# Tail of the second feed-forward block: the last two output rows' plain down products moved to the end in column halves, with sum slots and the final norm rearranged to match

A Trainium2 kernel in Tile, reviewed for correctness before it was run.

## The reference

~~~python
import math
import jax, jax.numpy as jnp
from jax import lax
import numpy as np
D_MODEL = 1024
BATCH = 1
SEQ = 512
DEPTH = 1
HEAD_DIM = 64
N_DIFF_HEADS = (D_MODEL // 2) // (2 * HEAD_DIM)
N_DIL_HEADS = (D_MODEL // 2) // HEAD_DIM
DIFF_WIDTH = N_DIFF_HEADS * 2 * HEAD_DIM
DIL_WIDTH = N_DIL_HEADS * HEAD_DIM
MIX_WIDTH = DIFF_WIDTH + DIL_WIDTH
D_FF = 256 * ((8 * D_MODEL // 3 + 255) // 256)
DILATED_CONFIGS = ((128, 1), (512, 4), (2048, 16))
NUM_BUCKETS = 32
MAX_DISTANCE = 2048
N_BIAS_COLS = 2 * N_DIFF_HEADS + N_DIL_HEADS
Q_BLOCK = 128
EPS = 1e-6
kernel_name = 'hybrid_diffattn_dilated_macaron'
def rmsnorm(x, g):
    x32 = x.astype(jnp.float32)
    y = x32 * lax.rsqrt(jnp.mean(x32 * x32, axis=-1, keepdims=True) + EPS)
    return (y * g.astype(jnp.float32)).astype(x.dtype)
def swiglu(x, w_gate, w_up, w_down):
    return (jax.nn.silu(x @ w_gate) * (x @ w_up)) @ w_down
def t5_bucket(dist):
    n = jnp.maximum(dist, 0)
    max_exact = NUM_BUCKETS // 2
    nf = jnp.maximum(n, 1).astype(jnp.float32)
    large = max_exact + (jnp.log(nf / max_exact) / math.log(MAX_DISTANCE / max_exact)
                         * (NUM_BUCKETS - max_exact)).astype(jnp.int32)
    large = jnp.minimum(large, NUM_BUCKETS - 1)
    return jnp.where(n < max_exact, n, large)
def lambda_init(layer):
    return 0.8 - 0.6 * math.exp(-0.3 * layer)
def diff_attention(q, k, v, lam, bias_table):
    B, H, _, S, Dh = q.shape
    nb = S // Q_BLOCK
    scale = Dh ** -0.5
    k_pos = jnp.arange(S)
    q_blocks = q.reshape(B, H, 2, nb, Q_BLOCK, Dh).transpose(3, 0, 1, 2, 4, 5)
    v32 = v.astype(jnp.float32)
    table = bias_table.astype(jnp.float32)
    def one_block(args):
        q_blk, start = args
        s = jnp.einsum('bhmqd,bhmkd->bhmqk', q_blk, k).astype(jnp.float32) * scale
        dist = (start + jnp.arange(Q_BLOCK))[:, None] - k_pos[None, :]
        bias = table[t5_bucket(dist)].transpose(2, 0, 1).reshape(H, 2, Q_BLOCK, S)
        s = jnp.where(dist >= 0, s + bias, -jnp.inf)
        p = jax.nn.softmax(s, axis=-1)
        a = p[:, :, 0] - lam * p[:, :, 1]
        return jnp.einsum('bhqk,bhkd->bhqd', a, v32)
    out = lax.map(one_block, (q_blocks, jnp.arange(nb) * Q_BLOCK))
    return out.transpose(1, 2, 0, 3, 4).reshape(B, H, S, 2 * Dh)
def dilated_branch(q, k, v, window, dil, bias_table):
    B, H, S, Dh = q.shape
    W = window // dil
    Ld = S // dil
    nb = -(-Ld // W)
    Lp = nb * W
    scale = Dh ** -0.5
    def regroup(t):
        t = t.reshape(B, H, Ld, dil, Dh).transpose(0, 1, 3, 2, 4)
        t = jnp.pad(t, ((0, 0), (0, 0), (0, 0), (0, Lp - Ld), (0, 0)))
        return t.reshape(B, H, dil, nb, W, Dh)
    def with_prev(t):
        prev = jnp.pad(t, ((0, 0), (0, 0), (0, 0), (1, 0), (0, 0), (0, 0)))[:, :, :, :nb]
        return jnp.concatenate([prev, t], axis=4)
    qg = regroup(q)
    kw = with_prev(regroup(k))
    vw = with_prev(regroup(v))
    s = jnp.einsum('bhrnqd,bhrnkd->bhrnqk', qg, kw).astype(jnp.float32) * scale
    a_idx = jnp.arange(W)[:, None]
    c_idx = jnp.arange(2 * W)[None, :]
    dist = a_idx + W - c_idx
    key_idx = jnp.arange(nb)[:, None, None] * W - W + c_idx[None]
    valid = ((dist >= 0) & (dist <= W))[None] & (key_idx >= 0)
    bias = bias_table.astype(jnp.float32)[t5_bucket(dist * dil)].transpose(2, 0, 1)
    s = jnp.where(valid, s + bias[None, :, None, None], -jnp.inf)
    m = jnp.max(s, axis=-1)
    e = jnp.exp(s - m[..., None])
    l = jnp.sum(e, axis=-1)
    o = jnp.einsum('bhrnqk,bhrnkd->bhrnqd', e, vw.astype(jnp.float32)) / l[..., None]
    def restore(t):
        tail = t.shape[5:]
        t = t.reshape((B, H, dil, Lp) + tail)[:, :, :, :Ld]
        t = jnp.moveaxis(t, 2, 3)
        return t.reshape((B, H, S) + tail)
    return restore(o), restore(m), restore(l)
def dilated_attention(q, k, v, bias_table):
    outs = [dilated_branch(q, k, v, w, d, bias_table) for (w, d) in DILATED_CONFIGS]
    m_all = jnp.stack([br[1] for br in outs])
    l_all = jnp.stack([br[2] for br in outs])
    o_all = jnp.stack([br[0] for br in outs])
    wts = l_all * jnp.exp(m_all - jnp.max(m_all, axis=0, keepdims=True))
    wts = wts / jnp.sum(wts, axis=0, keepdims=True)
    return jnp.sum(wts[..., None] * o_all, axis=0)
def token_mixer(h, w_in, w_out, lq1, lk1, lq2, lk2, subln_gain, rel_bias, layer):
    B, S, _ = h.shape
    proj = h @ w_in
    qa, ka, va, qb, kb, vb = jnp.split(
        proj, [DIFF_WIDTH, 2 * DIFF_WIDTH, 3 * DIFF_WIDTH,
               3 * DIFF_WIDTH + DIL_WIDTH, 3 * DIFF_WIDTH + 2 * DIL_WIDTH], axis=-1)
    qa = qa.reshape(B, S, N_DIFF_HEADS, 2, HEAD_DIM).transpose(0, 2, 3, 1, 4)
    ka = ka.reshape(B, S, N_DIFF_HEADS, 2, HEAD_DIM).transpose(0, 2, 3, 1, 4)
    va = va.reshape(B, S, N_DIFF_HEADS, 2 * HEAD_DIM).transpose(0, 2, 1, 3)
    lam0 = lambda_init(layer)
    f32 = jnp.float32
    lam = (jnp.exp(jnp.sum(lq1.astype(f32) * lk1.astype(f32)))
           - jnp.exp(jnp.sum(lq2.astype(f32) * lk2.astype(f32))) + lam0)
    oa = diff_attention(qa, ka, va, lam, rel_bias[:, :2 * N_DIFF_HEADS])
    oa = rmsnorm(oa, subln_gain) * (1.0 - lam0)
    oa = oa.transpose(0, 2, 1, 3).reshape(B, S, DIFF_WIDTH)
    qb = qb.reshape(B, S, N_DIL_HEADS, HEAD_DIM).transpose(0, 2, 1, 3)
    kb = kb.reshape(B, S, N_DIL_HEADS, HEAD_DIM).transpose(0, 2, 1, 3)
    vb = vb.reshape(B, S, N_DIL_HEADS, HEAD_DIM).transpose(0, 2, 1, 3)
    ob = dilated_attention(qb, kb, vb, rel_bias[:, 2 * N_DIFF_HEADS:])
    ob = ob.transpose(0, 2, 1, 3).reshape(B, S, DIL_WIDTH)
    mixed = jnp.concatenate([oa, ob], axis=-1).astype(h.dtype)
    return mixed @ w_out
def setup_inputs(seed: int = 0) -> dict:
    key = jax.random.key(seed)
    ks = jax.random.split(key, 20)
    f32 = jnp.float32
    nrm = lambda k, shape, scale: jax.random.normal(k, shape, f32) * scale
    gain = lambda k, shape: 1.0 + 0.05 * jax.random.normal(k, shape, f32)
    return {
        'x': jax.random.normal(ks[0], (BATCH, SEQ, D_MODEL), f32),
        'ffn1_norm': gain(ks[1], (DEPTH, D_MODEL)),
        'ffn1_w_gate': nrm(ks[2], (DEPTH, D_MODEL, D_FF), D_MODEL ** -0.5),
        'ffn1_w_up': nrm(ks[3], (DEPTH, D_MODEL, D_FF), D_MODEL ** -0.5),
        'ffn1_w_down': nrm(ks[4], (DEPTH, D_FF, D_MODEL), D_FF ** -0.5),
        'mix_norm': gain(ks[5], (DEPTH, D_MODEL)),
        'w_in': nrm(ks[6], (DEPTH, D_MODEL, 3 * MIX_WIDTH), D_MODEL ** -0.5),
        'lambda_q1': nrm(ks[7], (DEPTH, HEAD_DIM), 0.1),
        'lambda_k1': nrm(ks[8], (DEPTH, HEAD_DIM), 0.1),
        'lambda_q2': nrm(ks[9], (DEPTH, HEAD_DIM), 0.1),
        'lambda_k2': nrm(ks[10], (DEPTH, HEAD_DIM), 0.1),
        'subln_gain': gain(ks[11], (DEPTH, 2 * HEAD_DIM)),
        'w_out': nrm(ks[12], (DEPTH, MIX_WIDTH, D_MODEL), MIX_WIDTH ** -0.5),
        'ffn2_norm': gain(ks[13], (DEPTH, D_MODEL)),
        'ffn2_w_gate': nrm(ks[14], (DEPTH, D_MODEL, D_FF), D_MODEL ** -0.5),
        'ffn2_w_up': nrm(ks[15], (DEPTH, D_MODEL, D_FF), D_MODEL ** -0.5),
        'ffn2_w_down': nrm(ks[16], (DEPTH, D_FF, D_MODEL), D_FF ** -0.5),
        'rel_bias': nrm(ks[17], (NUM_BUCKETS, N_BIAS_COLS), 0.3),
        'final_norm': gain(ks[18], (D_MODEL,)),
    }
def reference(x, ffn1_norm, ffn1_w_gate, ffn1_w_up, ffn1_w_down, mix_norm, w_in,
              lambda_q1, lambda_k1, lambda_q2, lambda_k2, subln_gain, w_out,
              ffn2_norm, ffn2_w_gate, ffn2_w_up, ffn2_w_down, rel_bias, final_norm):
    for layer in range(DEPTH):
        x = x + 0.5 * swiglu(rmsnorm(x, ffn1_norm[layer]),
                             ffn1_w_gate[layer], ffn1_w_up[layer], ffn1_w_down[layer])
        x = x + token_mixer(rmsnorm(x, mix_norm[layer]), w_in[layer], w_out[layer],
                            lambda_q1[layer], lambda_k1[layer], lambda_q2[layer], lambda_k2[layer],
                            subln_gain[layer], rel_bias, layer)
        x = x + 0.5 * swiglu(rmsnorm(x, ffn2_norm[layer]),
                             ffn2_w_gate[layer], ffn2_w_up[layer], ffn2_w_down[layer])
    return rmsnorm(x, final_norm)
_drawn_inputs = setup_inputs
def setup_inputs(seed=0):
    import zlib
    import numpy as np
    out = dict(_drawn_inputs(seed))
    spreads = {}
    factors = {'lambda_k1': 25.056,
     'lambda_q2': 27.944,
     'lambda_k2': 42.028,
     'ffn2_norm': 3.125,
     'lambda_q1': 8.0,
     'mix_norm': 3.91}
    for name, (base, spread) in spreads.items():
        noise = np.random.default_rng([zlib.crc32(name.encode()), seed]).standard_normal(out[name].shape)
        drawn = base * np.exp(spread * noise) if base else spread * noise
        out[name] = __import__('jax').numpy.asarray(drawn.astype(out[name].dtype))
    for name, factor in factors.items():
        out[name] = (out[name] * factor).astype(out[name].dtype)
    return out
~~~

## The kernel before

This version passed the check below.

Parts that the change does not touch are left out, as marked.

~~~python
import heapq
import math
from contextlib import ExitStack
import numpy as np
import concourse.bacc as _bacc
import concourse.bass as bass
import concourse.tile as _tile
from concourse import mybir
from concourse._compat import with_exitstack
from concourse.bass_utils import run_bass_kernel_spmd as _run
from concourse.masks import make_identity
F32 = mybir.dt.float32
F32R = mybir.dt.float32r
I32 = mybir.dt.int32
AF = mybir.ActivationFunctionType
ALU = mybir.AluOpType
AX = mybir.AxisListType
P = 128
S = 512
D = 1024
FF = 2816
KD = D // P
JF = FF // P
HD = 64
NQ = S // P
EPS = 1e-6
LAM0 = 0.8 - 0.6 * math.exp(-0.3 * 0)
NB = 32
MAXD = 2048
RL = 640
BIG = 1.0e30
LAM_MAX = 1.0e30
WARM = 7
DIRECT = (0, 7)
EARLY = (5, 3)
PAIRED = (6, 4)
PLAIN = 6
SEVEN = (("a11", "w", "b11"), ("s3", "z", "t3"), ("s2", "x", "t2"), ("a12", "w", "b21"),
         ("s1", "y", "t1"), ("a22", "x", "t4"), ("s4", "y", "b22"))
LAST_SEVEN = SEVEN[:4] + (SEVEN[5], SEVEN[4], SEVEN[6])
PAIR_SLOTS = ((6, 7, 16, 17, 18, 19, 20), (28, 29, 30, 31, 32, 33, 21),
              (34, 35, 36, 37, 38, 39, 40), (41, 42, 12, 13, 43, 14, 15))
GROUP_SUMS = (((8, 9), (10, 11), (8, 9), (10, 11)), ((8, 9), (10, 11), (0, 1), (2, 3)))
STEP, PLAIN_STEP = 1410, 4080
HS = S // 2
ODD = 8
F32_MAX = 3.4028234e38
PSUM = bass.MemoryType.PSUM
DRAM = bass.MemoryType.DRAM
OFF = [0, 128, 384, 768]
@with_exitstack
def tile_macaron(ctx: ExitStack, tc, xs, xT, wf, wgu1, wst1, wd1, wdg1, wqk, wv, wo, wgu2, wst2, wd2,
                 wdg2, lams, relb, onehot, addc, out):
    nc = tc.nc
    V, A, G, T = nc.vector, nc.scalar, nc.gpsimd, nc.tensor
    ctx.enter_context(tc.manual_schedule(engines={mybir.EngineType.PE}))
    cp = ctx.enter_context(tc.tile_pool(name="cp", bufs=1))
    sl = ctx.enter_context(tc.tile_pool(name="sl", bufs=1))
    tp = ctx.enter_context(tc.tile_pool(name="tp", bufs=2))
    wp = ctx.enter_context(tc.tile_pool(name="wp", bufs=3))
    sp = ctx.enter_context(tc.tile_pool(name="sp", bufs=4))
    pp = ctx.enter_context(tc.tile_pool(name="pp", bufs=4, space=PSUM))
    dp = ctx.enter_context(tc.tile_pool(name="dp", bufs=1, space=DRAM))
    def slot(i, nm, dt=F32):
        return sl.tile([P, S], dt, tag=f"slot{i}", name=nm)
    def mm_bank(nm):
        return pp.tile([P, S], F32, tag="mm", name=nm, bufs=4)
    cp.tile([P, 96], F32, tag="pad", name="pad")
    xh = [cp.tile([P, S], F32R, tag=f"xh{k}", name=f"xh{k}") for k in range(KD)]
    xl = [cp.tile([P, S], F32R, tag=f"xl{k}", name=f"xl{k}") for k in range(KD)]
    sq = cp.tile([P, S], F32, tag="sq", name="sq")
    ones_m = cp.tile([P, P], F32, tag="ones", name="ones_m")
    ident = cp.tile([P, P], F32, tag="ident", name="ident")
    x = [None] + [cp.tile([P, S], F32, tag=f"x{k}", name=f"x{k}")[:] for k in range(1, KD)]
    x0 = sp.tile([P, S + 4 * KD + 1], F32, tag="x0", name="x0", bufs=1)
    sm = x0[:, S:]
    x[0] = x0[:, :S]
    w_all = wp.tile([P, 6 * 1024 + ODD], F32R, tag="w", name="w", bufs=1)
    w_used = [0]
    def w_place(shift=0):
        o = w_used[0] % 3 * 1024 + shift
        w_used[0] += 1
        return w_all[:, o:o + 1024], w_all[:, 3072 + o:4096 + o]
    def load_w(src, nm, n=1024, shift=0):
        raw = wp.tile([P, 1024], F32, tag="raw", name=f"raw_{nm}")
        nc.sync.dma_start(raw[:, :n], src)
        return (raw, *w_place(shift))
    def split_w(raw, h, l, a, b):
        A.copy(h[:, a:b], raw[:, a:b])
        V.tensor_tensor(l[:, a:b], raw[:, a:b], h[:, a:b].bitcast(F32), op=ALU.subtract)
    def get_w(src, nm, n=1024, shift=0):
        raw, h, l = load_w(src, nm, n, shift)
        split_w(raw, h, l, 0, n)
        return h, l
    def mm3(po, wh, wl, mh, ml, first, last, on=False):
        T.matmul(po, wh, mh, start=first, stop=False, skip_group_check=on)
        T.matmul(po, wh, ml, start=False, stop=False, skip_group_check=on)
        T.matmul(po, wl, mh, start=False, stop=last, skip_group_check=on)
    def gain(norm, k):
        return sm[:, norm * KD + k:norm * KD + k + 1]
# ... lines 101 to 111 left out
    def square_x(k):
        if k == 0:
            A.activation(sq[:], x[k], AF.Square)
        else:
            t = tp.tile([P, S], F32, tag="ob", name=f"sqt{k}")
            A.activation(t[:], x[k], AF.Square)
            G.tensor_tensor(sq[:], sq[:], t[:], op=ALU.add)
    def rsqrt_steps(v, n, nm):
        yi = sp.tile([P, n], I32, tag=f"yi{n}", name=f"yi_{nm}")
        t = sp.tile([P, n], F32, tag=f"yt{n}", name=f"yt_{nm}")
# ... lines 122 to 135 left out
    def rstd(nm, res):
        def means():
            ps = pp.tile([P, S], F32, tag="s", name=f"st_{nm}", bufs=2)
# ... lines 139 to 141 left out
            v = sp.tile([P, NQ], F32, tag="nv", name=f"nv_{nm}")
            V.tensor_scalar_add(v[:], ps[:, :NQ], EPS)
            y = rsqrt_small(v[:], NQ, nm)
            col = res["col"] = sp.tile([P, NQ], F32, tag="rcol", name=f"rcol_{nm}")
            V.tensor_copy(col[:], y)
            dg = res["dg"] = tp.tile([P, S], F32, tag="ptb", name=f"dg_{nm}")
            for i in range(NQ):
                V.tensor_scalar_mul(dg[:, i * P:(i + 1) * P], ident[:], col[:, i:i + 1])
        def spread():
            pb = pp.tile([P, S], F32, tag="s", name=f"bc_{nm}", bufs=2)
            T.matmul(pb[:], ones_m[:], res["dg"][:], start=True, stop=True)
            bc = res["bc"] = cp.tile([P, S], F32, tag="rbc", name=f"rbc_{nm}")
            V.tensor_copy(bc[:], pb[:])
        return means, spread
    def ffn(wgu, wst, wd, wdg, n0, n1, norm, early, res, nm, hooks, ended, first=None,
# ... lines 157 to 165 left out
        def gate(j, pg, pu):
            t1 = tp.tile([P, S], F32, tag="ptb", name=f"t1{nm}{j}")
            if j < n0:
# ... lines 169 to 171 left out
                t2 = tp.tile([P, S], F32, tag="ob", name=f"t2{nm}{j}")
# ... lines 173 to 178 left out
        def normed_x(p):
            for k in (2 * p, 2 * p + 1):
                n = slot(8 + k, f"nx{nm}{k}")
                nx.append(n)
                V.scalar_tensor_tensor(n[:], x[k], gain(norm, k), res["bc"][:],
# ... lines 184 to 186 left out
        def t_places():
            rows = [tp.tile([P, 5 * HS], F32R, tag=f"pr{p % 2}", name=f"tt{nm}{p}")
                    for p in range(4)]
            more = tp.tile([P, 12 * HS], F32R, tag="tx", name=f"tx{nm}", bufs=1)
            tl.extend(t[:, :4 * HS] for t in rows)
            th.extend(more[:, 4 * p * HS:4 * (p + 1) * HS] for p in range(3))
            th.append([t[:, 4 * HS:] for t in rows])
        def normed_t(p):
            if p == 0:
                t_places()
            t0, t1 = nx[2 * p], nx[2 * p + 1]
            u0, u1 = slice(0, HS), slice(HS, S)
            V.tensor_tensor(t0[:, u0], t0[:, u0], t0[:, u1], op=ALU.subtract)
            V.tensor_tensor(t0[:, u1], t1[:, u1], t0[:, u1], op=ALU.subtract)
            V.scalar_tensor_tensor(t1[:, u1], t1[:, u1], -1.0, t0[:, u0],
                                   op0=ALU.mult, op1=ALU.subtract)
            V.scalar_tensor_tensor(t1[:, u0], t1[:, u1], -1.0, t1[:, u0],
                                   op0=ALU.mult, op1=ALU.subtract)
            for i, t in enumerate((t0, t1)):
                c = slice(i * S, (i + 1) * S)
                if p < 3:
                    A.copy(th[p][:, c], t[:])
                    V.tensor_tensor(tl[p][:, c], t[:], th[p][:, c].bitcast(F32), op=ALU.subtract)
                else:
                    for q, u in enumerate((u0, u1)):
                        h = th[p][2 * i + q]
                        A.copy(h, t[:, u])
                        V.tensor_tensor(tl[p][:, i * S + q * HS:i * S + (q + 1) * HS], t[:, u],
                                        h.bitcast(F32), op=ALU.subtract)
        def up(j):
            wh, wl = up_w[j]
            pu = ups[j] = pp.tile([P, S], F32, tag="t", name=f"pu{nm}{j}", bufs=2)
            for k in range(KD):
                o = k // 2 * P + k % 2 * 4 * P
                o = slice(o, o + P)
                mm3(pu[:], wh[:, o], wl[:, o], xh[k][:], xl[k][:], k == 0, k == KD - 1)
                yield k
        def up_weights(j):
            up_w[j] = get_w(wst[j - n1][1], f"su{nm}{j}")
        ups, up_w = {}, {}
        left, right = slice(0, HS), slice(HS, S)
        units = [("g", n1)]
        for j in range(n1 + 2, PLAIN + 8, 2):
            units += [("g", j), ("u", j)]
        units += [("p", m) for m in range(5)] + [("d", 0, m) for m in range(0, KD, 2)]
        for j in range(PLAIN + 8, JF, 2):
            units += [("g", j), ("u", j)]
        units += [("p", m) for m in range(5, KD)] + [("d", 1, m) for m in range(0, KD, 2)]
        ops, begin, starts, now = [], {}, [], 0
        for u in units:
            begin[u] = len(ops)
            seven = LAST_SEVEN if last is not None and u == units[-1] else SEVEN
            for o in (("p",),) if u[0] == "p" else seven:
                ops.append((u, o))
                starts.append(now)
                now += PLAIN_STEP if u[0] == "p" else STEP
        starts.append(now)
        def rows(u):
            if u[0] == "d":
                return wdg[u[1], u[2]], wdg[u[1], u[2] + 1]
            return [wst[u[1] + i - n1][int(u[0] == "u")] for i in range(2)]
        def sum_slots(u):
            if u[0] == "d":
                return GROUP_SUMS[u[1]][u[2] // 2]
            if u == units[0]:
                return PAIR_SLOTS[0][:2]
            if u[1] == PLAIN + 8:
                return GROUP_SUMS[0][u[0] == "u"]
            o = 2 if u[0] == "g" else 4
            return PAIR_SLOTS[(u[1] - PLAIN) // 2 % 4][o:o + 2]
        sums, raws, second, made, half, g, hs = {}, {}, {}, {}, [], {}, {}
        def weight_sums(u):
            r0, r1 = rows(u)
            a11, a21, a22 = r0[:, :512], r1[:, :512], r1[:, 512:]
            sums[u] = []
            for i, (a, b) in enumerate(((a21, a22), (a11, a21))):
                t = slot(sum_slots(u)[i], f"s{2 * i + 1}{nm}{'_'.join(map(str, u))}")
                nc.sync.dma_start(t[:], a)
                nc.gpsimd.dma_start(t[:], b, accum_op=ALU.add)
                sums[u].append(t)
        def load(u):
            raws[u] = []
            whole = [wd[u[1]]] if u[0] == "p" else [rows(u)[0], rows(u)[1][:, 512:]]
            for a in whole:
                t = wp.tile([P, 1024], F32, tag="raw", name=f"raw{len(raws[u])}{nm}{u[0]}")
                nc.sync.dma_start(t[:, :a.shape[-1]], a)
                raws[u].append(t)
        def source(t):
            u, o = ops[t]
            r0 = raws[u][0]
            if o[0] == "p":
                return r0[:, :PLAIN * P]
            return {"a11": r0[:, :512], "a12": r0[:, 512:], "a22": raws[u][-1][:, :512],
                    "s1": sums[u][0][:], "s3": sums[u][1][:], "s2": second.get(u),
                    "s4": second.get(u)}[o[0]]
        def total(t):
            u, o = ops[t]
            r0 = raws[u][0]
            if o[0] == "s2":
                s2 = second[u] = tp.tile([P, S], F32, tag="ob", name=f"s2{nm}{t}")[:]
                V.tensor_tensor(s2, sums[u][0][:], r0[:, :512], op=ALU.add)
            else:
                V.tensor_tensor(second[u], r0[:, 512:], second[u], op=ALU.add)
        def high(t):
            u, o = ops[t]
            if o[0] == "p":
                half.clear()
                h, l = w_place()
                made[t] = h[:, :PLAIN * P], l[:, :PLAIN * P]
            else:
                if not half:
                    h, l = w_place(ODD)
                    half.extend([(h[:, :512], l[:, :512]), (h[:, 512:], l[:, 512:])])
                    if t and ops[t - 1][1][0] == "p":
                        half.pop(0)
                made[t] = half.pop(0)
            A.copy(made[t][0], source(t))
        def low(t):
            h, l = made[t]
            V.tensor_tensor(l, source(t), h.bitcast(F32), op=ALU.subtract)
        def moving(u, block):
            if u[0] == "d":
                return [hs[PLAIN + 8 * u[1] + 2 * p][block] for p in range(4)]
            if block[0] == "b":
                k, c = int(block[1]) - 1, (left, right)[int(block[2]) - 1]
                return [(xh[2 * p + k][:, c], xl[2 * p + k][:, c]) for p in range(4)]
            i = ("t1", "t3", "t4", "t2").index(block)
            c = slice(i * HS, (i + 1) * HS)
            return [(th[p][i] if p == 3 else th[p][:, c], tl[p][:, c]) for p in range(4)]
        events, count = [], [0]
        def at(time, rank, f, *a):
            count[0] += 1
            heapq.heappush(events, (time, rank, count[0], f, a))
        def put(time, f, *a):
            at(time, 0, f, *a)
        def run(until):
            while events and events[0][0] <= until:
                _, _, _, f, a = heapq.heappop(events)
                f(*a)
        def add(o, a, b):
            V.tensor_tensor(o, a, b, op=ALU.add)
        def mul(o, a, b):
            V.tensor_tensor(o, a, b, op=ALU.mult)
        def less(o, a, b):
            V.tensor_tensor(o, a, b, op=ALU.subtract)
        def stt(o, a, f, b, op1):
            V.scalar_tensor_tensor(o, a, f, b, op0=ALU.mult, op1=op1)
        def product(t):
            u, o = ops[t]
            h, l = made.pop(t)
            if o[0] == "p":
                m = u[1]
                po = mm_bank(f"pd{nm}{m}")
                for k in range(PLAIN):
                    c = slice(k * P, (k + 1) * P)
                    mm3(po[:], h[:, c], l[:, c], ah[k][:], al[k][:], k == 0, k == PLAIN - 1)
                put(starts[t + 1], stt, x[m], po[:], 0.5, x[m], ALU.add)
                return
            if t == begin[u]:
                made[u] = {}
                for b, tag in zip("wxyz", bank_tags(u)):
                    made[u][b] = pp.tile([P, S], F32, tag=tag, name=f"p{b}{u[0]}{nm}{t}",
                                         bufs=4 if tag == "mm" else 2)[:, :HS]
            banks = made[u]
            seeded = o[0] not in ("a11", "s3")
            for p, mv in enumerate(moving(u, o[2])):
                c = slice(p * P, (p + 1) * P)
                mm3(banks[o[1]], h[:, c], l[:, c], *mv, not seeded and p == 0, p == 3, seeded)
            if o[0] == "a11":
                put(starts[t + 1], A.copy, banks["x"], banks["w"])
            elif o[0] == "s2":
                put(starts[t + 1], A.copy, banks["y"], banks["x"])
            elif u[0] == "d":
                down_step(starts[t + 1], u, o[0], banks)
            else:
                pair_step(starts[t + 1], u, o[0], banks)
        def bank_tags(u):
            seq = [v for v in units if v[0] != "p"]
            n = seq.index(u)
            return ("mm",) * 4 if n == 0 or n % 2 else ("s", "t", "t", "s")
        def pair_step(t, u, o, banks):
            j = u[1]
            pw, px, py, pz = (banks[b] for b in "wxyz")
            p7 = (sq if u[0] == "u" else res["bc"])[:, left]
            def silu(r, c, p, scale=1.0):
                if r not in g.setdefault(j, {}):
                    g[j][r] = tp.tile([P, S], F32, tag="ptb", name=f"g{r}{nm}{j}")
                A.activation(g[j][r][:, c], p, AF.Silu, scale=scale)
            def times_up(r, c):
                mul(g[j][r][:, c], ups[j + r][:, c], g[j][r][:, c])
            if o == "s3":
                put(t, A.copy, p7, pz)
            elif u[0] == "g":
                if o == "a12":
                    if j == n1:
                        put(t, silu, 0, left, pw)
                        put(t + STEP, times_up, 0, left)
                    else:
                        at(t + STEP, 2, silu, 0, left, pw)
                elif o == "s1":
                    put(t, add, res["bc"][:, right], py, p7)
                elif o == "a22":
                    put(t, add, p7, px, p7)
                    put(t + STEP * (j > n1), silu, 1, slice(0, S), res["bc"][:], -1.0)
                elif o == "s4":
                    put(t, silu, 0, right, py)
                    if j == n1:
                        put(t, times_up, 1, slice(0, S))
                        put(t + STEP, times_up, 0, right)
                        kept(j, t, t - 2 * STEP, t + STEP)
            else:
                g0, g1 = g[j][0], g[j][1]
                if o == "a12":
                    put(t, mul, g0[:, left], pw, g0[:, left])
                elif o == "s1":
                    put(t, add, sq[:, right], py, p7)
                elif o == "a22":
                    put(t, add, sq[:, left], px, p7)
                    put(t, stt, g1[:], sq[:], -1.0, g1[:], ALU.mult)
                elif o == "s4":
                    put(t, mul, g0[:, right], py, g0[:, right])
                    kept(j, t - STEP, t - 3 * STEP, t)
        def kept(j, t1, t0, t2):
# ... lines 410 to 414 left out
            def parts(t, h, l, a):
                put(t, cast, h, a)
                put(t + STEP, rest, l, a, h)
            if j < PLAIN:
                for r, t in ((1, t1), (0, t2)):
                    h = ah[j + r] = slot(j + r, f"ah{nm}{j + r}", F32R)
                    l = al[j + r] = slot(JF + j + r, f"al{nm}{j + r}", F32R)
                    parts(t + STEP, h[:], l[:], g[j][r][:])
                return
            places = [lambda n=n, i=i: slot(i, f"h{n}{nm}{j}", F32R)
                      for n, i in enumerate(PAIR_SLOTS[(j - PLAIN) // 2 % 4])]
            t = {}
            def b11():
                t["b"] = places[0]()
                A.copy(t["b"][:, left], g0[:, left])
            def b2():
                t["h2"] = places[1]()
# ... lines 432 to 444 left out
            def t1_rest():
                t["l1"] = places[6]()
                rest(t["l1"][:], g1[:], t["h1"][:])
                b = hs[j] = {"b11": (t["b"][:, left], t["b"][:, right])}
                for n, i, c in (("b21", 2, left), ("b22", 2, right), ("t1", 0, left),
                                ("t3", 0, right), ("t4", 1, left), ("t2", 1, right)):
                    b[n] = t[f"h{i}"][:, c], t[f"l{i}"][:, c]
            put(t0 + STEP, b11)
            put(t0 + 2 * STEP, lambda: rest(t["b"][:, right], g0[:, left], t["b"][:, left]))
            put(t1 + STEP, b2)
            n = max(t1, t2)
            put(n, less, g0[:, left], g0[:, left], g0[:, right])
            put(n + STEP, b2_rest)
            put(n + STEP, less, g0[:, right], g1[:, right], g0[:, right])
            put(n + 2 * STEP, t0_parts)
            put(n + 2 * STEP, stt, g1[:, right], g1[:, right], -1.0, g0[:, left], ALU.subtract)
            put(n + 2 * STEP, stt, g1[:, left], g1[:, right], -1.0, g1[:, left], ALU.subtract)
            at(n + 3 * STEP, 5, t1_parts)
            late = 2 * STEP * (j > n1)
            at(n + 3 * STEP + late, 1, t0_rest)
            at(n + 4 * STEP + late, 1, t1_rest)
        def down_step(t, u, o, banks):
            _, group, m = u
            pw, px, py, pz = (banks[b] for b in "wxyz")
            p7 = res["bc"][:, left]
            x0_, x1_ = x[m], x[m + 1]
            if o == "s3":
                put(t, A.copy, p7, pz)
                for c in (left, right):
                    put(t + STEP, stt, x1_[:, c], p7, -0.5, x1_[:, c], ALU.add)
            elif o == "a12":
                put(t, stt, x0_[:, left], pw, 0.5, x0_[:, left], ALU.add)
            elif o == "s1":
                put(t, stt, x1_[:, right], py, -0.5, x1_[:, right], ALU.add)
            elif o == "a22":
                put(t, stt, x1_[:, left], px, -0.5, x1_[:, left], ALU.add)
            else:
                put(t, stt, x0_[:, right], py, 0.5, x0_[:, right], ALU.add)
            if last is not None and u == units[-1]:
                last(t, o, put)
            elif group == 1 and o in ("a22", "s4"):
                ended(m + (o == "a22"), t, put)
        def pipeline():
            seen = {}
            for t, (u, o) in enumerate(ops):
                if o[0] == "p":
                    at(starts[t] - 2 * PLAIN_STEP, 1, load, u)
                    at(starts[t] - 3 * STEP, 3, high, t)
                    at(starts[t] - 2 * STEP, 2.5, low, t)
                else:
                    if t == begin[u]:
                        if u != units[0]:
                            time, s0 = starts[t] - 14 * STEP, sum_slots(u)
                            if s0 in seen:
                                time = max(time, starts[begin[seen[s0]] + 2])
                            seen[s0] = u
                            if u == ("g", PLAIN + 10):
                                time += STEP
                            at(time, 1, weight_sums, u)
                        at(starts[t] - 7 * STEP, 1.5, load, u)
                    if o[0] in ("s2", "s4"):
                        at(starts[t] - 5 * STEP, 2, total, t)
                    at(starts[t] - 4 * STEP, 3, high, t)
                    at(starts[t] - 3 * STEP, 2.5, low, t)
                at(starts[t], 4, product, t)
            if bias is not None:
                at(starts[begin["p", 5]], 5, bias[0])
                at(starts[begin["d", 1, 0] + 2], 5, bias[1])
            up_weights(n1 + 1)
            for i in range(2):
                for k in up(n1 + i):
                    prepared(n1 + i, k)
                    run((8 * i + k - 15) * 680)
            run(1 << 40)
        j0 = 0
        if first is not None:
            j0 = 2
            due += first
# ... lines 523 to 530 left out
        for j in range(j0, n1):
# ... lines 532 to 535 left out
            if j == 2 and first is not None:
                pg, pu = [pp.tile([P, S], F32, tag="t", name=f"p{c}{nm}2", bufs=2) for c in "gu"]
            else:
                pg = mm_bank(f"pg{nm}{j}")
                pu = mm_bank(f"pu{nm}{j}")
            for hf in range(2):
                wh, wl = get_w(wgu[j, hf], f"gu{nm}{j}_{hf}")
                for kk in range(4):
                    k = hf * 4 + kk
                    for c, pt in ((0, pg), (1, pu)):
                        o = kk * 256 + c * P
                        mm3(pt[:], wh[:, o:o + P], wl[:, o:o + P], mv[0][k][:], mv[1][k][:],
                            k == 0, k == KD - 1)
                    if (j, k) in hooks:
                        hooks[j, k]()
                        while due and "bc" in res:
                            gate(*due.pop(0))
                    if (j, k) == (n1 - 1, 5):
                        up_weights(n1)
                    prepared(j, k)
                    if (j, k) == (n0, 0):
                        weight_sums(units[0])
            due.append((j, pg, pu))
            while due and "bc" in res:
                gate(*due.pop(0))
        with order, tc.manual_schedule(engines={mybir.EngineType.DVE, mybir.EngineType.Activation}):
            pipeline()
    G.memset(ones_m[:], 1.0)
    ones_d = sp.tile([P, 1], F32, tag="onesd", name="ones_d", bufs=1)
    G.memset(ones_d[:], 1.0 / D)
    one = sp.tile([P, 1], F32, tag="one", name="one", bufs=1)
    A.copy(one[:], ones_d[:])
    warm = pp.tile([P, S], F32, tag="s", name="warm", bufs=2)
    for i in range(WARM):
# ... lines 570 to 575 left out
    with tc.manual_schedule(engines={mybir.EngineType.DVE, mybir.EngineType.Activation}):
        for t in range(4):
            raw = wp.tile([P, 1024], F32, tag="raw", name=f"raw_f{t}")
# ... lines 579 to 606 left out
    dt_ = dp.tile([16, RL], F32, name="bias_rows")
    bias_in = []
    def bias_load():
        oh = tp.tile([P, 1280], F32, tag="pr0", name="oh")[:NB, :RL]
        nc.gpsimd.dma_start(oh, onehot)
        rb = sp.tile([NB, 16], F32, tag="rb", name="rb", bufs=1)
        nc.gpsimd.dma_start(rb[:], relb)
        ac = tp.tile([P, 1280], F32, tag="pr1", name="ac")[:16, :RL]
        nc.gpsimd.dma_start(ac, addc)
        bias_in.extend([oh, rb, ac])
    def bias_rows():
        oh, rb, ac = bias_in
        bv = tp.tile([P, 1280], F32, tag="pr0", name="bv")[:16, :RL]
        for c0 in (0, 320):
            pb = pp.tile([P, S], F32, tag="s", name=f"pbias{c0}", bufs=2)
# ... lines 622 to 634 left out
    def squared(m, t, put):
# ... lines 636 to 639 left out
        def square():
            sqt[0] = tp.tile([P, S], F32, tag="ptb", name=f"sqd{m}")
# ... lines 642 to 652 left out
    lt = tp.tile([P, S], F32, tag="ob", name="lt")[:, :4 * HD].rearrange("p (a d) -> p a d", a=4)
    nc.gpsimd.dma_start(lt.rearrange("p a d -> p (a d)"), lams.to_broadcast([P, 4 * HD]))
    lp = tp.tile([P, S], F32, tag="ob", name="lp")[:, :2 * HD].rearrange("p (a d) -> p a d", a=2)
    V.tensor_tensor(lp, lt[:, 0:2, :], lt[:, 2:4, :], op=ALU.mult)
    ls = sp.tile([P, 2], F32, tag="lme", name="ls", bufs=1)
    V.reduce_sum(ls[:], lp, axis=AX.X)
    A.activation(ls[:], ls[:], AF.Exp)
    nlam = sp.tile([P, 1], F32, tag="nlam", name="nlam", bufs=1)
    V.tensor_tensor(nlam[:], ls[:, 1:2], ls[:, 0:1], op=ALU.subtract)
    V.tensor_scalar_add(nlam[:], nlam[:], -LAM0)
    keep = sp.tile([P, 1], F32, tag="keep", name="keep", bufs=1)
# ... lines 664 to 666 left out
    kap = sp.tile([P, 1], F32, tag="kap", name="kap", bufs=1)
# ... lines 668 to 671 left out
    kap_eps = sp.tile([P, 1], F32, tag="kape", name="kap_eps", bufs=1)
    V.tensor_scalar(kap_eps[:], kap[:], EPS, kap[:], op0=ALU.mult, op1=ALU.mult)
    kap_top = sp.tile([P, 1], F32, tag="kapt", name="kap_top", bufs=1)
    V.tensor_scalar(kap_top[:], kap[:], F32_MAX, kap[:], op0=ALU.mult, op1=ALU.mult)
    sub8 = sp.tile([P, 1], F32, tag="sub8", name="sub8", bufs=1)
# ... lines 677 to 683 left out
    held = {}
    def unit(src, nm):
        units.append((src, nm))
        return len(units) - 1
# ... lines 688 to 695 left out
    def low(n, c):
        raw, h, l = loaded[n]
        V.tensor_tensor(l[:, c:c + 512], raw[:, c:c + 512], h[:, c:c + 512].bitcast(F32),
                        op=ALU.subtract)
    def prep(n, now=False):
        if n >= len(units):
            return
# ... lines 703 to 802 left out
    def attention(u, s):
        diff = u < 4
        st = {}
        def begin():
            st["b"] = [strip(2 * u + m, (u % 2) * 2 + m) for m in range(2)]
            st["pr"] = [tp.tile([P, 1280], F32, tag=f"pr{m}", name=f"pr{u}{m}") for m in range(2)]
            for n in ("mx", "ls", "rl"):
                st[n] = sp.tile([P, 2, NQ], F32, tag=n, name=f"{n}{u}")
            for n in ("cc", "cs", "ss"):
                st[n] = sp.tile([P, NQ], F32, tag=n, name=f"{n}{u}")
        def score(m, i):
# ... lines 814 to 817 left out
            ps = pp.tile([P, S], F32, tag="s", name=f"sc{u}{m}{i}", bufs=2)
# ... lines 819 to 837 left out
        def turn(m, i):
            w = (i + 1) * P
            pt = pp.tile([P, S], F32, tag="t", name=f"pt{u}{m}{i}", bufs=2)
# ... lines 841 to 843 left out
            ptb = tp.tile([P, S], F32, tag="ptb", name=f"ptb{u}{m}{i}", bufs=2)
# ... lines 845 to 855 left out
        def squares():
            ob_ = tp.tile([P, S], F32, tag="ob", name=f"ob{u}")
# ... lines 858 to 863 left out
        def mean():
            f = st["f"] = sp.tile([P, NQ, 1], F32, tag="f", name=f"f{u}")
# ... lines 866 to 869 left out
            st["y"], st["rs"] = rsqrt_steps(ss[:], NQ, f"a{u}")
        def scale(a=0, b=NQ):
            po3, ob = st["po3"][:, a:b], st["ob"][:, a:b]
            if diff:
# ... lines 874 to 881 left out
        def finish():
            ot = pp.tile([P, S], F32, tag="t", name=f"ot{u}", bufs=2)
# ... lines 884 to 932 left out
    WO = 3
# ... lines 934 to 941 left out
    def wo_chunk(m, c):
        if c == 0:
            if m + 2 < WO:
                prep(wo_units[m] + 2)
            wo_ps[m] = mm_bank(f"pwo{m}")
        wo_mm(m, range(2 * c, 2 * c + 2))
    for m in range(WO):
        chunks += [lambda m=m, c=c: wo_chunk(m, c) for c in range(3)]
    chunks += [lambda m=m: wo_mm(m, [KD - 2]) for m in range(WO)]
    means, spread = rstd("n2", held)
    put(3, 9, means)
# ... lines 953 to 958 left out
    with tc.manual_schedule(engines={mybir.EngineType.PE, mybir.EngineType.DVE,
                                     mybir.EngineType.Activation}):
        lows = []
        for t in range(max(len(chunks), max(at) + 1)):
            evs = sorted(at.get(t, []), key=lambda e: e[0])
            for r, f, a in evs:
                if r < 10:
# ... lines 966 to 973 left out
            if later:
                hi_, lo_ = later.pop(0)
                hi_()
                lows.append(lo_)
        assert not later
        for f in lows:
            f()
    def wo_end(m):
        V.tensor_tensor(x[m], wo_ps[m][:], x[m], op=ALU.add)
        split_x(m, 2, early[0][m], early[1][m])
        square_x(m)
# ... lines 985 to 990 left out
    for m in range(WO, KD):
        if m > WO:
            prep(wo_units[m], True)
        wo_ps[m] = mm_bank(f"pwo{m}")
        wo_mm(m, range(KD))
        wo_end(m)
    eps = sp.tile([P, 1], F32, tag="eps", name="eps", bufs=1)
    G.memset(eps[:], EPS)
    root = sp.tile([P, 1], F32, tag="root", name="root", bufs=1)
    fin = {}
    def last(t, o, put):
        left, right = slice(0, HS), slice(HS, S)
        if o == "s3":
            fin["sq"] = [slot(4 + i, f"sql{i}") for i in range(2)]
        q6, q7 = fin["sq"]
        for name, n, q, c in (("a12", KD - 2, q6, left), ("a22", KD - 1, q7, left),
                              ("s1", KD - 1, q7, right), ("s4", KD - 2, q6, right)):
            if o == name:
                put(t, A.activation, q[:, c], x[n][:, c], AF.Square)
        if o == "s3":
            put(t, A.activation, root[:], eps[:], AF.Sqrt)
        elif o == "s1":
            put(t, final_means, 0)
        elif o == "s4":
            put(t, final_end)
    def final_means(hh):
        ps = pp.tile([P, S], F32, tag="mm", name=f"st_n4{hh}", bufs=4)
        n = NQ // 2
        for i in range(n):
            c = slice((hh * n + i) * P, (hh * n + i + 1) * P)
            for q, src in enumerate((sq, *fin["sq"])):
                T.matmul(ps[:, i:i + 1], src[:, c], ones_d[:, 0:1], start=q == 0, stop=q == 2)
        y = sp.tile([P, n], F32, tag="ly", name=f"ly{hh}")
        t = sp.tile([P, n], F32, tag="lt", name=f"lt{hh}")
        A.activation(y[:], ps[:, :n], AF.Sqrt, bias=eps[:])
        V.reciprocal(y[:], y[:])
        V.scalar_tensor_tensor(t[:], y[:], -0.5, y[:], op0=ALU.mult, op1=ALU.mult)
        V.scalar_tensor_tensor(t[:], ps[:, :n], EPS, t[:], op0=ALU.add, op1=ALU.mult)
        V.scalar_tensor_tensor(y[:], t[:], 1.5, y[:], op0=ALU.add, op1=ALU.mult)
        dg = fin["dg", hh] = tp.tile([P, S], F32, tag="ptb", name=f"dgl{hh}")
        for i in range(n):
            V.tensor_scalar_mul(dg[:, i * P:(i + 1) * P], ident[:], y[:, i:i + 1])
    def final_spread(hh):
        pb = fin["pb", hh] = pp.tile([P, S], F32, tag="mm", name=f"bcl{hh}", bufs=4)
        T.matmul(pb[:, :HS], ones_m[:], fin["dg", hh][:, :HS], start=True, stop=True)
    def final_out(hh, pairs):
        c = slice(hh * HS, (hh + 1) * HS)
        pb = fin["pb", hh]
        for g2 in pairs:
            y = cp.tile([P, S], F32, tag=f"xh{hh * 4 + g2}", name=f"y{hh}{g2}")
            y2 = y[:].rearrange("p (m q) -> p m q", m=2)
            for j in range(2):
                m = 2 * g2 + j
                V.scalar_tensor_tensor(y2[:, j, :], x[m][:, c], sm[:, 3 * KD + m:3 * KD + m + 1],
                                       pb[:, :HS], op0=ALU.mult, op1=ALU.mult)
                if hh == 1 and g2 == KD // 2 - 1:
                    nc.sync.dma_start(out[m * P:(m + 1) * P, c], y2[:, j, :])
            if hh == 0 or g2 < KD // 2 - 1:
                nc.sync.dma_start(
                    out[2 * g2 * P:(2 * g2 + 2) * P, c].rearrange("(m p) q -> p m q", p=P), y2)
    def final_end():
        final_spread(0)
        final_out(0, range(1))
        final_means(1)
        final_out(0, range(1, 4))
        final_spread(1)
        final_out(1, range(4))
    n3 = {}
    means, spread = rstd("n3", n3)
    ffn(wgu2, wst2, wd2, wdg2, EARLY[1], PAIRED[1], 2, early, n3, "b",
        {(0, 4): means, (0, 7): spread}, squared, last=last)
_INS = ["xs", "xT", "wf", "wgu1", "wst1", "wd1", "wdg1", "wqk", "wv", "wo", "wgu2", "wst2", "wd2", "wdg2",
        "lams", "relb", "onehot", "addc"]
_OUT_SHAPE = [D, S]
# ... lines 1065 to 1072 left out
def _shape_constants():
    d = np.arange(RL) - (P - 1)
    b = _bucket(d)
    ok = (d >= 0) & (d < S)
    onehot = ((np.arange(NB)[:, None] == b[None, :]) & ok[None, :]).astype(np.float32)
    mult = ((d <= 128) * 1 + (d % 4 == 0) * 1 + (d % 16 == 0) * 1) * ok
    addc = np.zeros((16, RL), np.float32)
# ... lines 1080 to 1082 left out
def kernel(x, ffn1_norm, ffn1_w_gate, ffn1_w_up, ffn1_w_down, mix_norm, w_in,
# ... lines 1084 to 1098 left out
    def group_tiles(w):
        t = w[:, :, PLAIN * P:].reshape(KD, P, 2, 4, 2, P)
        return np.ascontiguousarray(t.transpose(2, 0, 1, 4, 3, 5)).reshape(2, KD, P, 8 * P)
    wi = a(w_in[0])
# ... lines 1103 to 1105 left out
    wv = np.ascontiguousarray(np.stack([va, vb]).reshape(2, 2, 4, P, 2, 256)
                              .transpose(0, 4, 1, 3, 2, 5)).reshape(4, 2, P, 1024)
    gcol = lambda g: a(g).reshape(KD, P).T
    smalls = np.concatenate([gcol(ffn1_norm), gcol(mix_norm), gcol(ffn2_norm), gcol(final_norm),
                             a(subln_gain).reshape(P, 1)], axis=1)
# ... lines 1111 to 1137 left out
    args = [nc.dram_tensor(n + "_dram", arrays[n].shape, mybir.dt.from_np(arrays[n].dtype),
                           kind="ExternalInput").ap() for n in _INS]
    args.append(nc.dram_tensor("out_0_dram", _OUT_SHAPE, F32, kind="ExternalOutput").ap())
# ... lines 1141 to 1145 left out
~~~

## The change

In the second feed-forward block, the plain part of the down projection for output tiles 6 and 7 now runs last, split into a left and a right column half. The left columns of x are then complete while TensorE still works on the right ones, so the final norm's mean, reciprocal root, broadcast and first stores for the left half overlap with matmuls. The weight-sum buffers of the second down group and the square buffers move off the slots that hold the first six activation tiles, because those tiles must now live to the end. One square tile is folded into `sq`, so each mean takes two matmuls per column instead of three.

~~~diff
--- before.py
+++ after.py
@@ -36,13 +36,12 @@
 PAIRED = (6, 4)
 PLAIN = 6
 SEVEN = (("a11", "w", "b11"), ("s3", "z", "t3"), ("s2", "x", "t2"), ("a12", "w", "b21"),
          ("s1", "y", "t1"), ("a22", "x", "t4"), ("s4", "y", "b22"))
-LAST_SEVEN = SEVEN[:4] + (SEVEN[5], SEVEN[4], SEVEN[6])
 PAIR_SLOTS = ((6, 7, 16, 17, 18, 19, 20), (28, 29, 30, 31, 32, 33, 21),
               (34, 35, 36, 37, 38, 39, 40), (41, 42, 12, 13, 43, 14, 15))
-GROUP_SUMS = (((8, 9), (10, 11), (8, 9), (10, 11)), ((8, 9), (10, 11), (0, 1), (2, 3)))
-STEP, PLAIN_STEP = 1410, 4080
+GROUP_SUMS = ((8, 9), (10, 11))
+STEP, PLAIN_STEP, HALF_STEP = 1410, 4080, 2130
 HS = S // 2
 ODD = 8
 F32_MAX = 3.4028234e38
 PSUM = bass.MemoryType.PSUM
@@ -227,32 +226,35 @@
         left, right = slice(0, HS), slice(HS, S)
         units = [("g", n1)]
         for j in range(n1 + 2, PLAIN + 8, 2):
             units += [("g", j), ("u", j)]
-        units += [("p", m) for m in range(5)] + [("d", 0, m) for m in range(0, KD, 2)]
+        plain = 5 if last is None else 3
+        units += [("p", m) for m in range(plain)] + [("d", 0, m) for m in range(0, KD, 2)]
         for j in range(PLAIN + 8, JF, 2):
             units += [("g", j), ("u", j)]
-        units += [("p", m) for m in range(5, KD)] + [("d", 1, m) for m in range(0, KD, 2)]
+        units += [("p", m) for m in range(plain, KD if last is None else KD - 2)]
+        units += [("d", 1, m) for m in range(0, KD, 2)]
+        if last is not None:
+            units += [(h, m) for h in "lr" for m in (KD - 2, KD - 1)]
         ops, begin, starts, now = [], {}, [], 0
         for u in units:
             begin[u] = len(ops)
-            seven = LAST_SEVEN if last is not None and u == units[-1] else SEVEN
-            for o in (("p",),) if u[0] == "p" else seven:
+            for o in ((u[0],),) if u[0] in "plr" else SEVEN:
                 ops.append((u, o))
                 starts.append(now)
-                now += PLAIN_STEP if u[0] == "p" else STEP
+                now += {"p": PLAIN_STEP, "l": HALF_STEP, "r": HALF_STEP}.get(u[0], STEP)
         starts.append(now)
         def rows(u):
             if u[0] == "d":
                 return wdg[u[1], u[2]], wdg[u[1], u[2] + 1]
             return [wst[u[1] + i - n1][int(u[0] == "u")] for i in range(2)]
         def sum_slots(u):
             if u[0] == "d":
-                return GROUP_SUMS[u[1]][u[2] // 2]
+                return GROUP_SUMS[u[2] // 2 % 2]
             if u == units[0]:
                 return PAIR_SLOTS[0][:2]
             if u[1] == PLAIN + 8:
-                return GROUP_SUMS[0][u[0] == "u"]
+                return GROUP_SUMS[u[0] == "u"]
             o = 2 if u[0] == "g" else 4
             return PAIR_SLOTS[(u[1] - PLAIN) // 2 % 4][o:o + 2]
         sums, raws, second, made, half, g, hs = {}, {}, {}, {}, [], {}, {}
         def weight_sums(u):
@@ -265,17 +267,17 @@
                 nc.gpsimd.dma_start(t[:], b, accum_op=ALU.add)
                 sums[u].append(t)
         def load(u):
             raws[u] = []
-            whole = [wd[u[1]]] if u[0] == "p" else [rows(u)[0], rows(u)[1][:, 512:]]
+            whole = [wd[u[1]]] if u[0] in "pl" else [rows(u)[0], rows(u)[1][:, 512:]]
             for a in whole:
                 t = wp.tile([P, 1024], F32, tag="raw", name=f"raw{len(raws[u])}{nm}{u[0]}")
                 nc.sync.dma_start(t[:, :a.shape[-1]], a)
                 raws[u].append(t)
         def source(t):
             u, o = ops[t]
             r0 = raws[u][0]
-            if o[0] == "p":
+            if o[0] in ("p", "l"):
                 return r0[:, :PLAIN * P]
             return {"a11": r0[:, :512], "a12": r0[:, 512:], "a22": raws[u][-1][:, :512],
                     "s1": sums[u][0][:], "s3": sums[u][1][:], "s2": second.get(u),
                     "s4": second.get(u)}[o[0]]
@@ -288,11 +290,11 @@
             else:
                 V.tensor_tensor(second[u], r0[:, 512:], second[u], op=ALU.add)
         def high(t):
             u, o = ops[t]
-            if o[0] == "p":
+            if o[0] in ("p", "l"):
                 half.clear()
-                h, l = w_place()
+                h, l = w_place(ODD * (o[0] == "l"))
                 made[t] = h[:, :PLAIN * P], l[:, :PLAIN * P]
             else:
                 if not half:
                     h, l = w_place(ODD)
@@ -332,8 +334,11 @@
         def stt(o, a, f, b, op1):
             V.scalar_tensor_tensor(o, a, f, b, op0=ALU.mult, op1=op1)
         def product(t):
             u, o = ops[t]
+            if o[0] in ("l", "r"):
+                half_product(t, u[1], o[0])
+                return
             h, l = made.pop(t)
             if o[0] == "p":
                 m = u[1]
                 po = mm_bank(f"pd{nm}{m}")
@@ -359,10 +364,21 @@
             elif u[0] == "d":
                 down_step(starts[t + 1], u, o[0], banks)
             else:
                 pair_step(starts[t + 1], u, o[0], banks)
+        def half_product(t, m, o):
+            c = left if o == "l" else right
+            h, l = made[t] if o == "l" else made[t - 2]
+            po = mm_bank(f"p{o}{nm}{m}")
+            for k in range(PLAIN):
+                w = slice(k * P, (k + 1) * P)
+                mm3(po[:, :HS], h[:, w], l[:, w], ah[k][:, c], al[k][:, c],
+                    k == 0, k == PLAIN - 1)
+                last(starts[t], m, o, k, put)
+            put(starts[t + 1], stt, x[m][:, c], po[:, :HS], 0.5, x[m][:, c], ALU.add)
+            last(starts[t + 1], m, o, PLAIN, put)
         def bank_tags(u):
-            seq = [v for v in units if v[0] != "p"]
+            seq = [v for v in units if v[0] not in "plr"]
             n = seq.index(u)
             return ("mm",) * 4 if n == 0 or n % 2 else ("s", "t", "t", "s")
         def pair_step(t, u, o, banks):
             j = u[1]
@@ -479,20 +495,18 @@
             elif o == "a22":
                 put(t, stt, x1_[:, left], px, -0.5, x1_[:, left], ALU.add)
             else:
                 put(t, stt, x0_[:, right], py, 0.5, x0_[:, right], ALU.add)
-            if last is not None and u == units[-1]:
-                last(t, o, put)
-            elif group == 1 and o in ("a22", "s4"):
+            if group == 1 and o in ("a22", "s4") and (last is None or m < KD - 2):
                 ended(m + (o == "a22"), t, put)
         def pipeline():
             seen = {}
             for t, (u, o) in enumerate(ops):
-                if o[0] == "p":
+                if o[0] in ("p", "l"):
                     at(starts[t] - 2 * PLAIN_STEP, 1, load, u)
                     at(starts[t] - 3 * STEP, 3, high, t)
                     at(starts[t] - 2 * STEP, 2.5, low, t)
-                else:
+                elif o[0] != "r":
                     if t == begin[u]:
                         if u != units[0]:
                             time, s0 = starts[t] - 14 * STEP, sum_slots(u)
                             if s0 in seen:
@@ -507,9 +521,9 @@
                     at(starts[t] - 4 * STEP, 3, high, t)
                     at(starts[t] - 3 * STEP, 2.5, low, t)
                 at(starts[t], 4, product, t)
             if bias is not None:
-                at(starts[begin["p", 5]], 5, bias[0])
+                at(starts[begin["p", plain]], 5, bias[0])
                 at(starts[begin["d", 1, 0] + 2], 5, bias[1])
             up_weights(n1 + 1)
             for i in range(2):
                 for k in up(n1 + i):
@@ -997,30 +1011,38 @@
     eps = sp.tile([P, 1], F32, tag="eps", name="eps", bufs=1)
     G.memset(eps[:], EPS)
     root = sp.tile([P, 1], F32, tag="root", name="root", bufs=1)
     fin = {}
-    def last(t, o, put):
-        left, right = slice(0, HS), slice(HS, S)
-        if o == "s3":
-            fin["sq"] = [slot(4 + i, f"sql{i}") for i in range(2)]
-        q6, q7 = fin["sq"]
-        for name, n, q, c in (("a12", KD - 2, q6, left), ("a22", KD - 1, q7, left),
-                              ("s1", KD - 1, q7, right), ("s4", KD - 2, q6, right)):
-            if o == name:
-                put(t, A.activation, q[:, c], x[n][:, c], AF.Square)
-        if o == "s3":
-            put(t, A.activation, root[:], eps[:], AF.Sqrt)
-        elif o == "s1":
-            put(t, final_means, 0)
-        elif o == "s4":
-            put(t, final_end)
+    def last(t, m, o, k, put):
+        hh = int(o == "r")
+        c = slice(hh * HS, (hh + 1) * HS)
+        if k == PLAIN:
+            q = fin.setdefault("sq", {})
+            if m not in q:
+                q[m] = slot(8 + m - (KD - 2), f"sql{m}")
+            put(t, A.activation, q[m][:, c], x[m][:, c], AF.Square)
+            if m == KD - 2:
+                put(t, lambda: V.tensor_tensor(sq[:, c], sq[:, c], q[m][:, c], op=ALU.add))
+            if (o, m) == ("r", KD - 1):
+                put(t, final_end)
+        elif (o, m, k) == ("l", KD - 2, 0):
+            A.activation(root[:], eps[:], AF.Sqrt)
+        elif (o, m, k) == ("r", KD - 2, PLAIN - 2):
+            final_means(0)
+            final_rstd(0)
+        elif (o, m, k) == ("r", KD - 1, PLAIN - 3):
+            final_spread(0)
+            final_out(0, range(1))
     def final_means(hh):
         ps = pp.tile([P, S], F32, tag="mm", name=f"st_n4{hh}", bufs=4)
         n = NQ // 2
         for i in range(n):
             c = slice((hh * n + i) * P, (hh * n + i + 1) * P)
-            for q, src in enumerate((sq, *fin["sq"])):
-                T.matmul(ps[:, i:i + 1], src[:, c], ones_d[:, 0:1], start=q == 0, stop=q == 2)
+            for q, src in enumerate((sq, fin["sq"][KD - 1])):
+                T.matmul(ps[:, i:i + 1], src[:, c], ones_d[:, 0:1], start=q == 0, stop=q == 1)
+        fin["ps", hh] = ps
+    def final_rstd(hh):
+        ps, n = fin["ps", hh], NQ // 2
         y = sp.tile([P, n], F32, tag="ly", name=f"ly{hh}")
         t = sp.tile([P, n], F32, tag="lt", name=f"lt{hh}")
         A.activation(y[:], ps[:, :n], AF.Sqrt, bias=eps[:])
         V.reciprocal(y[:], y[:])
@@ -1048,13 +1070,13 @@
             if hh == 0 or g2 < KD // 2 - 1:
                 nc.sync.dma_start(
                     out[2 * g2 * P:(2 * g2 + 2) * P, c].rearrange("(m p) q -> p m q", p=P), y2)
     def final_end():
-        final_spread(0)
-        final_out(0, range(1))
         final_means(1)
-        final_out(0, range(1, 4))
+        final_out(0, range(1, 2))
+        final_rstd(1)
         final_spread(1)
+        final_out(0, range(2, 4))
         final_out(1, range(4))
     n3 = {}
     means, spread = rstd("n3", n3)
     ffn(wgu2, wst2, wd2, wdg2, EARLY[1], PAIRED[1], 2, early, n3, "b",
~~~

## The check

The check is the build for the chip, then a run in the instruction-level simulator with its race detector on. The run must end, and the outputs must be finite and agree with the reference within bounds. The ways it can end:

A. it passes
B. a data race: two accesses to the same memory (SBUF, PSUM or DRAM) that nothing orders, a PSUM bank conflict among them
C. a semaphore race: a wait that different increments can meet, or an increment or clear that is not ordered with a wait and can change what the wait sees
D. deadlock or hang: instructions wait on each other for ever, whether the build finds the cycle, the simulator stops, or the run times out
E. NaN or inf turns up in an output or on the way
F. wrong values: finite, but they differ from the reference by more than the check allows
G. a read of memory that was never written or still holds another tile's data, or an access out of bounds
H. the build refuses the kernel: no space, an operand or instruction that the hardware rules do not allow, or a check of the builder such as low-precision accumulation
I. the chip stops the program with an error

## The review, before the run

**Weight places (least trusted).** `half_product` reads `made[t] if o == "l" else made[t - 2]`. The unit order is l6, l7, r6, r7, so `t - 2` is the matching left op. Both places must survive to the end.

- The second down group has 28 ops. Op 0 follows a "p" and drops its first half, so it sits alone in place n. Ops 1..26 fill n+1..n+13, and op 27 takes the first half of n+14.
- l6 gets n+15, which is physically n+12 (ops 23, 24). l7 gets n+16, physically n+13 (ops 25, 26).
- `high(l6)` is emitted at l6−3·STEP, the start of op 25 and ahead of its product. Products 23 and 24 are already emitted.
- `high(l7)` is at l6+2130−4230 = l6−2100. Product 26 was emitted at l6−2820. Op 27's place is not touched.
- No later `w_place` call exists, so r6 and r7 read intact weights. The shift `ODD * (o[0] == "l")` keeps l6 and l7 on the same grid as the down ops.

**Activation slots.** `ah` is in slots 0..5 and `al` in 22..27. The old `GROUP_SUMS` entries (0,1),(2,3) and the squares in 4,5 would now destroy live data. Both are gone: sums alternate (8,9),(10,11) and squares use 8,9. `PAIR_SLOTS` contains none of 0..5, 8..11 or 22..27.

**Sum slot reuse.** Sums are last read by `low` of s1 at begin+1·STEP. The `seen` rule delays the next DMA into the pair to begin+2. This holds for d10→d14 and d12→d16 in both blocks. Slots 8,9 are free of d14's sums well before the first square.

**Three plains before group 0.** 3·4080 = 12240, or 8.68 STEP. `hs[12]` is set at n+6·STEP, before d00 starts. Weight-place overlap of 8 columns between shifted and unshifted places was checked: `high` of d00's first op comes at T+6600, after p1's product at T+4080. The third op's comes at T+9420, after p2's at T+8160. The old group 1 already had exactly three plains.

**Raw buffers (3).** d00 loads two at T+2370 while p2 holds one. l6 loads at d16+1.21·STEP, when d16's first raw is finished. l7 loads at d16+2.72·STEP, when both are finished.

**PSUM.** d16 is non-plain unit 24, so it uses s,t,t,s. d14's four mm banks are released by d16's start. The mm order is pl6, pl7, pr6, st0, then pr7 (after pl6), pb0 (after pl7), st1, pb1. Each reuse follows a DVE or ScalarE read emitted earlier, so there is no cycle. Means and spread open their own banks, as the existing hooks already do inside open groups. Seeded accumulations need written bits in columns 0..255. Every earlier mm use in the second block sets them, and the narrow means come after the last seeded product.

**Order of the tail.** At `starts[t + 1]` the rank-0 events run as x update, Square, then the `sq` add. They precede the next product at rank 4. `final_means(0)` inside r6 at k=4 therefore sees `sq` with x6 left, and x7's left square. `final_means(1)` runs after the right square of x7, and x6's right square was added at r7's start. `ended` still covers tiles 0..5, so each square counts once.

**DVE, ScalarE and TensorE cycles.** `final_rstd(0)` waits on means in r6. Spread in r7 waits on that result. `final_out(0, range(1))` waits on spread. None waits on something later in its own engine's order.

**Output coverage.** Left pairs are 0, then 1, then 2 and 3; right pairs are 0..3. Their `xh` tags are distinct, and `xh` itself was last read by the pair products.

**Shapes and numerics.** Half products write and read only `po[:, :HS]`. The square tiles are read only in columns already written. The change in summation order is at fp32 rounding level.

**Remaining doubt.** The body of `squared` and some slot users are not shown. A hidden user of slots 8..11 during the first block's end could collide with the new sums.

A 0.90, B 0.01, C 0.01, D 0.03, E 0.01, F 0.02, G 0.01, H 0.01, I 0.00

Forecast: A.

## The result

The version passed the check.

## An earlier try

An earlier version of this change deadlocked:

~~~text
DeadlockException: Deadlock detected!
Tile s1bd_1_4_9972 (needed by I-9973, InstDMACopy from kernel.py::266) is waiting for a slot of tag 'slot0' of pool 'sl' (bufs=1); all of that tag's slots are held by ahb0_6695.
If the tiles on a line above must be live at the same time, raise bufs= for their tag or give some of them another tag.
  line 1163, in kernel: with _tile.TileContext(nc) as tc:
~~~

From that version to this one:

~~~diff
--- before.py
+++ after.py
@@ -33,19 +33,19 @@
 WARM = 7
 DIRECT = (0, 7)
 EARLY = (5, 3)
 PAIRED = (6, 4)
 PLAIN = 6
 SEVEN = (("a11", "w", "b11"), ("s3", "z", "t3"), ("s2", "x", "t2"), ("a12", "w", "b21"),
          ("s1", "y", "t1"), ("a22", "x", "t4"), ("s4", "y", "b22"))
 PAIR_SLOTS = ((6, 7, 16, 17, 18, 19, 20), (28, 29, 30, 31, 32, 33, 21),
               (34, 35, 36, 37, 38, 39, 40), (41, 42, 12, 13, 43, 14, 15))
-GROUP_SUMS = (((8, 9), (10, 11), (8, 9), (10, 11)), ((8, 9), (10, 11), (0, 1), (2, 3)))
+GROUP_SUMS = ((8, 9), (10, 11))
 STEP, PLAIN_STEP, HALF_STEP = 1410, 4080, 2130
 HS = S // 2
 ODD = 8
 F32_MAX = 3.4028234e38
 PSUM = bass.MemoryType.PSUM
 DRAM = bass.MemoryType.DRAM
 OFF = [0, 128, 384, 768]
 @with_exitstack
 def tile_macaron(ctx: ExitStack, tc, xs, xT, wf, wgu1, wst1, wd1, wdg1, wqk, wv, wo, wgu2, wst2, wd2,
@@ -243,23 +243,23 @@
                 starts.append(now)
                 now += {"p": PLAIN_STEP, "l": HALF_STEP, "r": HALF_STEP}.get(u[0], STEP)
         starts.append(now)
         def rows(u):
             if u[0] == "d":
                 return wdg[u[1], u[2]], wdg[u[1], u[2] + 1]
             return [wst[u[1] + i - n1][int(u[0] == "u")] for i in range(2)]
         def sum_slots(u):
             if u[0] == "d":
-                return GROUP_SUMS[u[1]][u[2] // 2]
+                return GROUP_SUMS[u[2] // 2 % 2]
             if u == units[0]:
                 return PAIR_SLOTS[0][:2]
             if u[1] == PLAIN + 8:
-                return GROUP_SUMS[0][u[0] == "u"]
+                return GROUP_SUMS[u[0] == "u"]
             o = 2 if u[0] == "g" else 4
             return PAIR_SLOTS[(u[1] - PLAIN) // 2 % 4][o:o + 2]
         sums, raws, second, made, half, g, hs = {}, {}, {}, {}, [], {}, {}
         def weight_sums(u):
             r0, r1 = rows(u)
             a11, a21, a22 = r0[:, :512], r1[:, :512], r1[:, 512:]
             sums[u] = []
             for i, (a, b) in enumerate(((a21, a22), (a11, a21))):
                 t = slot(sum_slots(u)[i], f"s{2 * i + 1}{nm}{'_'.join(map(str, u))}")
@@ -1012,19 +1012,19 @@
     G.memset(eps[:], EPS)
     root = sp.tile([P, 1], F32, tag="root", name="root", bufs=1)
     fin = {}
     def last(t, m, o, k, put):
         hh = int(o == "r")
         c = slice(hh * HS, (hh + 1) * HS)
         if k == PLAIN:
             q = fin.setdefault("sq", {})
             if m not in q:
-                q[m] = slot(4 + m - (KD - 2), f"sql{m}")
+                q[m] = slot(8 + m - (KD - 2), f"sql{m}")
             put(t, A.activation, q[m][:, c], x[m][:, c], AF.Square)
             if m == KD - 2:
                 put(t, lambda: V.tensor_tensor(sq[:, c], sq[:, c], q[m][:, c], op=ALU.add))
             if (o, m) == ("r", KD - 1):
                 put(t, final_end)
         elif (o, m, k) == ("l", KD - 2, 0):
             A.activation(root[:], eps[:], AF.Sqrt)
         elif (o, m, k) == ("r", KD - 2, PLAIN - 2):
             final_means(0)
~~~

## Why

**The slots decide it.** `half_product` reads `ah[k][:, c]` and `al[k][:, c]` for all six k, four times, as the last products of the second block. The first six activation tiles are therefore live to the end. The highs sit in slots 0..5 (`slot(j + r, f"ah{nm}{j + r}", F32R)`) and the lows from slot 22 on.

The earlier try kept the old `GROUP_SUMS`. Its entry (0,1) gave unit d,1,4 the tile `s1bd_1_4` in slot 0.

In code order, the holder `ahb0` is written first. The waiter comes next: the DMA that first writes `s1bd_1_4`. The last readers of `ahb0`, the half products, come after both.

The DMA waits for the release of `ahb0`, which waits for those half products. TensorE's order is fixed, and they stand behind the products of d,1,4, which need weights split from that DMA's sums. The build reported "held by ahb0_6695".

The repair alternates `GROUP_SUMS[u[2] // 2 % 2]` over slots 8..11, which `ah` and `al` do not use.

**The squares had the same fault.** The earlier try put `sql6` and `sql7` in slots 4 and 5, held by `ah` 4 and 5. The first Square would wait for products of r7. Those stand behind `final_means(0)`, which reads `sq` after that square was added. By the code this is a second cycle. It was not run alone, since the build stopped at slot 0. `slot(8 + m - (KD - 2), ...)` removes it.

**Reuse of 8..11.** Unit d,1,4 takes over the pair of d,1,0. The last read of the old sums is `low` of s1, at begin + 4 − 3 = 1 STEP. The rule `starts[begin[seen[s0]] + 2]` issues the new DMA one STEP later. The first use of the new sums is three STEPs before d,1,4 starts, which is begin + 11, so nine STEPs remain. The sums of d,1,4 are last read one STEP into that unit, long before the first Square.

**Weights kept for the right half.** `made[t - 2]` fits the order l6, l7, r6, r7. Tile 6 takes the place of ops 23 and 24 of the second group, and tile 7 that of ops 25 and 26. `high` of tile 6 is emitted at the start of op 25. `high` of tile 7 comes at l6−2100, after product 26 at l6−2820. Both writes thus follow the last reads in code order. No later `w_place` call follows. With three places in rotation, the first further call would have taken the place of op 27, and the second that of tile 6; issued ahead of r6, it would have put other weights under it (not run).

**Sums of squares.** At each boundary the heap emits the rank-0 events in push order: x update, Square, and for tile 6 the add into `sq`. A product at the same time has rank 4 and comes after them. `final_means(0)`, in r6 after k = 4, therefore sees both left halves. `final_end` is pushed after the last Square. The guard `(last is None or m < KD - 2)` keeps tiles 6 and 7 out of `ended`.

**Engine order at the tail.** Means in r6 feed `final_rstd(0)`. That feeds the spread in r7 after k = 3, and that feeds `final_out(0, range(1))`. Each waits only on work emitted earlier. `prb7` is the fifth user of the four "mm" banks from `plb6` on; the read that frees the bank of `plb6` was emitted at the end of l6.

**Not settled.** The body of `squared` and other users of slots are left out. The passing run shows that none of them made the check fail. Whether the 8-column shift for "l" is needed was not run. Nothing shows whether the tail became faster.

## On a chip

A simulator pass does not show how far the chip's Sqrt is off. The skill page "ScalarE: Activation LUTs" gives Sqrt a loose generation budget, though the code follows it with one correction step (`t[:], 1.5, y[:]`). Nothing shown measures whether HALF_STEP matches the chip or whether the overlap is gained there.

## The review in hindsight

The forecast was right. The deciding step is the paragraph on activation slots: "`ah` is in slots 0..5 and `al` in 22..27", with sums and squares moved to 8..11. The earlier try shows that this was a point where the change could fail.

The review named the weight places as least trusted, while the one shown failure, in the earlier try, came from the slots; that is a matter of emphasis, not an error. There is one flaw. The review wrote that the old entries "would now destroy live data". Under Tile a held slot is not overwritten. The new tile waits for the old one's last reader, and here that reader stands behind the waiter's own consumer, so the outcome is a deadlock in the build. The order in `units`, with "l" and "r" after the second down group, shows this before any run.

The checks of the sum slots' reuse, weight places and event ranks agree with the code.

## What to carry to other kernels

When a change moves a read to a later point, extend the life of every tile it reads, then list each tile that shares a tag with one of them. With one buffer per tag, a sharer first written, in code order, after the tile that the moved read uses and before that read deadlocks the build if that read stands, in a fixed engine order, behind something that needs the sharer. Check tables of slot numbers and single literals alike: here both the sum slots and the square slots had to move.
